# A change to a kernel

A Trainium2 kernel in raw Bass. Each change is traced through the code before it is run; then its result is given, and at the end why.

## The inputs

From the reference program:

~~~python
D_MODEL = 1024
BATCH = 1
SEQ = 512
DEPTH = 2
CHUNK = 64
MIX_WIDTH = D_MODEL
ATT_HEADS = 8
ATT_HEAD_DIM = 64
ATT_WIDTH = ATT_HEADS * ATT_HEAD_DIM
LEFT_CHUNKS = 8
BAND = (LEFT_CHUNKS + 1) * CHUNK
REL_CLIP = 256
RET_HEADS = 4
RET_HEAD_DIM = 128
RET_WIDTH = RET_HEADS * RET_HEAD_DIM
SPLIT_WIDTHS = (ATT_WIDTH, ATT_WIDTH, ATT_WIDTH, ATT_WIDTH,
                RET_WIDTH, RET_WIDTH, RET_WIDTH, RET_WIDTH)
IN_WIDTH = sum(SPLIT_WIDTHS)
EPS = 1e-6
ROPE_BASE = 10000.0
NEG_INF = -1e30
N_A = DEPTH // 2
N_B = DEPTH - N_A
N_HEADS = 16
HEAD_DIM = D_MODEL // N_HEADS
D_FF = 2816
CONV_WIDTH = 31
Q_BLOCK = 128
RMS_EPS = 1e-6
LN_EPS = 1e-5
HALF_STEP = 0.5
_drawn_inputs = setup_inputs
def setup_inputs(seed=0):
    out = dict(first_inputs(seed))
    for name, value in second_inputs(seed + 1).items():
        if name != "x":
            out[name + "_2"] = value
    return out
def setup_inputs(seed=0):
    import zlib
    import numpy as np
    out = dict(_drawn_inputs(seed))
    spreads = {}
    factors = {'rel_bias': 6.923,
     'ffn1_norm_2': 4.979,
     'mix_norm_2': 4.387,
     'ffn2_norm_2': 5.97,
     'conv_b_pw1_2': 26.036,
     'conv_b_dw_2': 20.044,
     'conv_ln_g_2': 16.39,
     'conv_ln_b_2': 32.674,
     'conv_b_pw2_2': 22.935,
     'kv_norm_2': 17.345,
     'final_norm_2': 8.742}
    for name, (base, spread) in spreads.items():
        noise = np.random.default_rng([zlib.crc32(name.encode()), seed]).standard_normal(out[name].shape)
        drawn = base * np.exp(spread * noise) if base else spread * noise
        out[name] = __import__('jax').numpy.asarray(drawn.astype(out[name].dtype))
    for name, factor in factors.items():
        out[name] = (out[name] * factor).astype(out[name].dtype)
    return out
~~~

## The kernel

This version passes the check below. Parts that the changes do not touch are left out, as marked.

~~~python
import math
import numpy as np
import concourse.bass as bass
from concourse import mybir
P = 128
DEPTH = 2
D_MODEL = 1024
SEQ = 512
KD = D_MODEL // P
ST = SEQ // P
ATT_HEADS, ATT_DIM = 8, 64
ATT_PAIRS = ATT_HEADS // 2
BAND_CHUNK = 64
REL_CLIP = 256
RET_HEADS, RET_DIM = 4, 128
# ... lines 16 to 19 left out
KF_HALF = KF // 2
# ... lines 21 to 41 left out
CHUNK = 16 * P
DOWN_CHUNK = KF_HALF * P
ROW = SEQ * 4
VECS = [
    ("norm0", KD), ("norm1", KD), ("final_gain", KD),
    ("ffn1_norm0", KD), ("ffn1_norm1", KD), ("mix_norm0", KD), ("mix_norm1", KD),
    ("ffn2_norm0", KD), ("ffn2_norm1", KD), ("kv_norm", KD), ("final_norm", KD),
# ... lines 49 to 59 left out
    def inc(self, instruction, by=1):
# ... lines 61 to 64 left out
class Loop:
# ... lines 66 to 68 left out
        self.before = {t: t.count for t in self.per}
# ... lines 70 to 74 left out
    def __exit__(self, *error):
        if error[0] is None:
            for t, m in self.per.items():
                assert t.count - self.before[t] == m, (t.count - self.before[t], m)
                t.count, t.offset = self.before[t] + (self.end - self.start) * m, 0
# ... lines 80 to 85 stand in the diff
                 slice(3 * QUARTER, CHUNK)]
HEAD_FIRST_OF = {(0, 0): 1, (0, 1): 2, (4, 0): 3}
ATT_UNITS = ATT_PAIRS * ST
RET_PRODUCTS = 8 * 2 * KD
LEAD, SHARE = 4, 7
# ... lines 91 to 96 left out
SB_STEPS = [[(0, 0)]]
# ... lines 98 to 106 left out
PIECES = 4
SB_HIGHS = {6: 0, 8: 1, 9: 2, 10: 3, 12: 4, 13: 5, 15: 6, 16: 7, 18: 8, 19: 9, 21: 10, 22: 11}
SB_LOWS = {i + 1: n for i, n in SB_HIGHS.items()}
def plan():
# ... lines 111 to 114 left out
    def ffn(n):
        return [(f"up{n}", KF, KF // 2), (f"down{n}", 2 * KD, 0)]
    order += ffn(0) + [("pw1", 8, 4), ("pw2", 4, 0)] + ffn(1) + [("k", 4, 2), ("v0", 2, 0), ("v1", 2, 0)]
    order += ffn(2) + [("q", 4, 0), ("o", 4, 0)] + ffn(3)
    first, uses, c, u = {}, {}, 0, 0
    for name, chunks, used in order:
        first[name], uses[name] = c, u
        c, u = c + chunks, u + used
    first["end"] = c
    return order, first, uses
def build(nc, x_t, positions, vecs_d, bias_d, decay_d, w_feat, w_tok, w_out, w_up, w_down, w_pw1, w_pw2,
# ... lines 126 to 128 left out
    order, first, uses = plan()
# ... lines 130 to 140 left out
    tmp = sb_rows("tmp", [P, 6, SEQ])
    sq_sum = sb("sq_sum", [P, SEQ])
    rms_b = sb("rms_b", [P, SEQ])
# ... lines 144 to 153 left out
    rms_t = small[:, 0:4]
# ... lines 155 to 165 left out
    zeros = small[:, 44:48]
# ... lines 167 to 213 left out
    SECOND = SPAN[2]
# ... lines 215 to 233 left out
    ps = nc.alloc_psum_tensor("ps", [P, 8, SEQ], f32)
# ... lines 235 to 237 left out
    def semaphore(name):
        return nc.alloc_semaphore(name)
# ... lines 240 to 242 left out
    chunk_done = semaphore("chunk_done")
# ... lines 244 to 260 left out
    x_updated = semaphore("x_updated")
    x_split = semaphore("x_split")
    y_split = semaphore("y_split")
    squares_ready = semaphore("squares_ready")
    squares_summed = semaphore("squares_summed")
    sums_done = semaphore("sums_done")
    root_ready = semaphore("root_ready")
    square_t_ready = semaphore("square_t_ready")
# ... lines 269 to 274 stand in the diff
    v_ready = semaphore("v_ready")
    staged = semaphore("staged")
    tile_done = semaphore("tile_done")
    x_gained = semaphore("x_gained")
    scores_done = semaphore("scores_done")
# ... lines 280 to 335 left out
    norm_no = {n: i for i, n in enumerate(
        ["att_in0", "att_in1", "final_gain", "up0", "pw1", "ln", "up1", "k", "q", "up3", "final"])}
    sum_no = {n: i - (i > norm_no["ln"]) for n, i in norm_no.items()}
    in_rows = ("pw1", "up1", "up3")
    turn_no = {n: i for i, n in enumerate(n for n in sum_no if n != "ln" and n not in in_rows)}
    updates = {"att_in1": 0, "final_gain": 8, "pw1": 16, "up1": 24, "k": 32, "q": 40, "up3": 48, "final": 56}
# ... lines 342 to 352 left out
    def col(name, j=0):
        return vecs[:, bass.ds(VCOL[name] + j, 1)]
    def sb_piece(n):
        name, c = (("q", 3), ("o", 0), ("o", 1))[n // PIECES]
        at = CHUNK // PIECES * (n % PIECES)
# ... lines 358 to 365 left out
    def _(sp):
        def stream(name, source, start=0, end=None):
            c0, w = first[name], width(name)
            def pair(i):
                for s in range(2):
                    if c0 or not isinstance(i, int) or i:
                        sp.wait_ge(lo_ready, c0 + 2 * i + s - 1)
                    sp.dma_start(raw[:, s, 0:w], source[2 * i + s, :, :]).then_inc(raw_full[s], 16)
# ... lines 374 to 380 left out
        def load_x(k):
            sp.dma_start(x[:, k, :], x_t[k, :, :]).then_inc(x_loaded[k], 16)
# ... lines 383 to 394 left out
        sp.dma_start(raw[:, 1, 0:CHUNK // 2], w_feat[0, 1, :, 0:CHUNK // 2]).then_inc(second_loaded, 16)
        sp.dma_start(raw[:, 1, CHUNK // 2:CHUNK], w_feat[0, 1, :, CHUNK // 2:CHUNK]).then_inc(raw_full[1], 16)
        sp.dma_start(vecs[:, KD:N_VECS], vecs_d[:, KD:N_VECS]).then_inc(vecs_loaded, 16)
# ... lines 398 to 400 left out
        def load_decay(half):
            heads = slice(2 * half, 2 * half + 2)
            sp.dma_start(decay[:, heads, :], decay_d[heads].rearrange("h p n -> p h n"))\
                .then_inc(decay_loaded[half], 16)
        for l in range(DEPTH):
            u0 = ATT_UNITS * l
            if l == 0:
                sp.dma_start(pos_raw[:, :], positions.partition_broadcast(P)).then_inc(pos_loaded, 16)
# ... lines 409 to 412 left out
            if l:
                sp.wait_ge(masked_ready, ST * RET_HEADS)
# ... lines 415 to 417 left out
            sp.wait_ge(scores_read, u0 + ST)
            load_bias(l, 2)
            stream(f"ret_v{l}", w_tok[l, 2:4])
            sp.wait_ge(scores_read, u0 + 2 * ST)
            load_bias(l, 3)
            stream(f"out{l}", w_out[l], 0, 1)
            sp.wait_ge(scores_read, u0 + 3 * ST)
            load_decay(0)
            sp.wait_ge(scores_read, u0 + 4 * ST)
# ... lines 427 to 431 left out
        for m, j in enumerate(CONV_ON_PE):
            if m == 2:
                stream("pw2", w_pw2, 0, 1)
            sp.wait_ge(conv_gated, m + 1)
            if m >= SHIFT_RING:
                sp.wait_ge(conv_done, m - SHIFT_RING + 1)
            for shift in range(SHIFTS):
                for b in range(SHIFTS):
                    sp.dma_start(shifted[CB * shift:CB * (shift + 1), m % SHIFT_RING, b, :],
# ... lines 441 to 447 left out
        sp.wait_ge(banks_free[0], uses["k"] + 2)
        sp.wait_ge(banks_free[1], uses["k"] + 2)
        sp.dma_start(k_spill, sb_k[:, :, :]).then_inc(spilled, 16)
# ... lines 451 to 453 left out
        sp.wait_ge(spilled, 32)
        sp.wait_ge(chunk_done, first["q"])
        sp.dma_start(sb_k[:, :, :], k_spill).then_inc(refilled, 16)
        sp.dma_start(sb_v[:, :, :], v_spill).then_inc(refilled, 16)
        stream("q", w_q, 1)
# ... lines 459 to 466 stand in the diff
    def _(pool):
        link = Tally(pool_link)
        def low_part(name, i, s):
            w = width(name)
            pool.wait_ge(hi_ready, first[name] + 2 * i + s + 1)
# ... lines 472 to 476 left out
        def low_parts(name, start=0):
# ... lines 478 to 480 left out
            elif name == "att_in0":
                pool.wait_ge(squares_summed, KD)
                for i in range(1, phase_chunks[name] // 2):
                    low_pair(name, i)
            elif phase_chunks[name] > 2:
# ... lines 486 to 498 left out
        for l in range(DEPTH):
# ... lines 500 to 504 left out
            pool.wait_ge(lo_ready, first[f"out{l}"] + 3)
            low_part(f"out{l}", 1, 1)
        for n in range(2):
            low_parts(f"up{n}")
            low_parts(f"down{n}")
            if n == 0:
                low_pair("pw1", 0)
                pool.wait_ge(chunk_done, first["pw1"])
                same = vecs[:, VCOL["same"]:VCOL["same"] + CB]
                for m in range(len(CONV_ON_PE)):
                    col0 = VCOL["w_shifted"] + TAP_GROUPS * SHIFTS * m
                    nc.gpsimd.tensor_tensor(
                        taps_diag[:, m, :, :, :].rearrange("p g b c -> p (g b) c"),
                        same.unsqueeze(1).to_broadcast([P, TAP_GROUPS * SHIFTS, CB]),
                        vecs[:, col0:col0 + TAP_GROUPS * SHIFTS].unsqueeze(2)
                        .to_broadcast([P, TAP_GROUPS * SHIFTS, CB]), ALU.mult).then_inc(diag_ready, 1)
                pool.wait_ge(conv_moved, 1)
                pool.wait_ge(conv_summed, 1)
                nc.gpsimd.tensor_tensor(conv_total, conv_out[:, CONV_ON_PE[0], :], conv_out[:, CONV_ON_DVE[0], :],
                                        ALU.add).then_inc(conv_total_made, 1)
                added = 1
                for on_pe, j in ((True, 1), (False, 1), (True, 2), (True, 3)):
# ... lines 527 to 529 left out
                    nc.gpsimd.tensor_tensor(conv_total, conv_total, part, ALU.add).then_inc(conv_total_made, 1)
                    added += 1
                pool.wait_ge(lo_ready, first["pw2"] + 2)
# ... lines 533 to 568 left out
                stage_sb(pair + 2, 0)
            if r == 2 and pair + 2 < SB_PAIRS:
                stage_sb(pair + 2, 2)
                stage_sb(pair + 2, 3)
        pool.wait_ge(lo_ready, first["o"] + 2)
# ... lines 574 to 579 stand in the diff
        def high_part(name, i, s, ahead=0):
            c = first[name] + 2 * i + s
            w = width(name)
            act.wait_ge(raw_full[s], 16 * (first[name] // 2 + i + 1))
            if first[name] or not isinstance(i, int) or i:
                act.wait_ge(chunk_done, c - 1)
            nc.scalar.activation(w_hi[:, s, 0:w], raw[:, s, 0:w], ACT.Copy).then_inc(hi_ready, 1)
        def norm_root(name):
            if name in in_rows:
                act.wait_ge(sums_done, sum_no[name] + 1)
                nc.scalar.activation(rms_b[:, :], ps[:, 7, :], ACT.Sqrt, scale=1.0 / D_MODEL, bias=eps_rms)\
                    .then_inc(root_ready, 1)
            else:
                root_of(name)
                row_of(name)
        def root_of(name):
            if name == "up0":
                act.wait_ge(square_t_ready, 1)
            else:
                act.wait_ge(sums_done, sum_no[name] + 1)
# ... lines 600 to 602 left out
        def row_of(name):
            act.wait_ge(rms_row_done, turn_no[name] + 1)
            nc.scalar.activation(rms_b[:, :], ps[:, 7, :], ACT.Copy).then_inc(rms_ready, 1)
        def layer(name, finish, norm=False, second_rounded=False):
            at = phase_names.index(name)
            following = phase_names[at + 1] if at + 1 < len(phase_names) else None
            pairs = phase_chunks[name] // 2
            def pair(i, last=False, first_pair=False):
# ... lines 611 to 621 left out
                elif not last:
                    high_part(name, i + 1, 0)
                elif following:
# ... lines 625 to 632 left out
            elif pairs == 3:
# ... lines 634 to 638 left out
        def square(norm, j, slot, apart=0):
            act.wait_ge(x_updated, updates[norm] + j + 1)
            act.wait_ge(squares_summed, KD * sum_no[norm] + j - apart)
            nc.scalar.activation(tmp[:, slot, :], x[:, j, :], ACT.Square).then_inc(squares_ready, 1)
        def squares_of_two(norm):
            def finish(i, s):
                square(norm, 4 * i + 2 * s, 4, 1 if i or s else 0)
                square(norm, 4 * i + 2 * s + 1, 5, 1)
# ... lines 647 to 653 stand in the diff
            def finish(i, s):
                for t in range(2):
                    tile = gates[:, tile0 + 2 * s + t, :]
                    act.wait_ge(gate_in, base_gate + 2 * s + t + 1)
                    nc.scalar.activation(tile, tile, ACT.Silu).then_inc(gate_out, 1)
            return finish
        def gate_in_place(name, func, bias_name=None):
            def finish(i, s):
                j = 2 * i + s
                act.wait_ge(gate_in, gates_before[name] + j + 1)
                bias_col = col(bias_name, KD + j) if bias_name else 0.0
                nc.scalar.activation(tmp[:, s, :], tmp[:, s, :], func, bias=bias_col).then_inc(gate_out, 1)
            return finish
        def values_by_token(name, target, bank=4):
            def finish(i, s):
                if s == 0:
                    return
                act.wait_ge(chunk_done, first[name] + 2)
                for t in range(ST):
                    ins = nc.scalar.activation(target[:, t, :], ps[:, bank + t, :], ACT.Copy,
                                               scale=rms_t[:, t:t + 1])
                ins.then_inc(v_ready, 1)
            return finish
        def round_x(j):
            act.wait_ge(x_loaded[j], 16)
            nc.scalar.activation(x_hi[:, j, :], x[:, j, :], ACT.Copy, scale=col("norm0", j)).then_inc(x_rounded, 1)
        def round_quarter(n):
# ... lines 681 to 684 left out
            nc.scalar.activation(w_hi[:, 0, HEAD_QUARTERS[n]], raw[:, 0, HEAD_QUARTERS[n]], ACT.Copy)\
# ... lines 686 to 704 left out
        nc.scalar.activation(w_hi[:, 1, 0:CHUNK // 2], raw[:, 1, 0:CHUNK // 2], ACT.Copy)\
# ... lines 706 to 709 left out
        for j in range(KD):
            if j >= 6:
                act.wait_ge(squares_summed, j - 5)
            nc.scalar.activation(tmp[:, j % 6, :], x[:, j, :], ACT.Square).then_inc(squares_ready, 1)
        act.wait_ge(vecs_loaded, 16)
        act.wait_ge(eps_made, 1)
        for l in range(DEPTH):
# ... lines 717 to 728 left out
            def att_exp(i, e):
                at, n = 2 * (i % 2) + e, P * (i % ST + 1)
# ... lines 731 to 734 left out
            def att_norm(i):
                at, n = 2 * (i % 2), P * (i % ST + 1)
# ... lines 737 to 741 left out
            def att_move(i, e):
# ... lines 743 to 746 left out
                nc.scalar.activation(prob(i, e)[:, 0:n], ps[:, 6, 0:n], ACT.Copy).then_inc(probs_moved, 1)
# ... lines 748 to 765 left out
            for i in range(RET_HEADS // 2):
                h0 = RET_HEADS * l + 2 * i
                for s in range(2):
                    act.wait_ge(ret_values, h0 + s + 1)
                    nc.scalar.activation(tmp[:, s, :], ps[:, 6 + s, :], ACT.Square).then_inc(ret_squares, 1)
# ... lines 771 to 775 left out
            if l == DEPTH - 1:
                high_part("up0", 0, 1)
                root_of("final_gain")
                for j in range(KD):
                    act.wait_ge(x_gained, j + 1)
                    act.wait_ge(squares_summed, KD * sum_no["up0"] + max(j - 1, 0))
                    nc.scalar.activation(tmp[:, 4 + j % 2, :], x[:, j, :], ACT.Square).then_inc(squares_ready, 1)
                act.wait_ge(squares_summed, KD * sum_no["up0"] + KD)
                act.wait_ge(rms_row_done, turn_no["final_gain"] + 1)
                nc.scalar.activation(gain_rms, ps[:, 7, :], ACT.Copy).then_inc(rms_ready, 1)
# ... lines 786 to 789 left out
        def conv_move(m):
            act.wait_ge(conv_done, m + 1)
            nc.scalar.activation(conv_out[:, CONV_ON_PE[m], :], ps[:, 4 + m % 2, :], ACT.Identity,
                                 bias=col("b_dw", CONV_ON_PE[m])).then_inc(conv_moved, 1)
# ... lines 794 to 802 left out
        for j in range(KD):
# ... lines 804 to 806 left out
            nc.scalar.activation(tmp[:, (4 + j) % LN_SLOTS, :], conv_out[:, j, :], ACT.Square)\
                .then_inc(squares_ready, 1)
# ... lines 809 to 812 left out
        for j in range(KD):
            act.wait_ge(ln_scaled, j + 1)
            nc.scalar.activation(conv_out[:, j, :], conv_out[:, j, :], ACT.Silu, scale=col("ln_g", j),
                                 bias=col("ln_b", j)).then_inc(ln_out, 1)
            act.wait_ge(ln_out, j + 1)
            nc.scalar.activation(ln_y_hi[:, j, :], conv_out[:, j, :], ACT.Copy).then_inc(ln_hi, 1)
# ... lines 819 to 821 left out
        for half in range(2):
# ... lines 823 to 830 left out
        def sb_weights(i, e):
# ... lines 832 to 834 left out
            if r == 0:
                at = SECOND if pair else 0
                if pair >= 2:
                    act.wait_ge(sb_values, 2 * (sb_step_of(pair - 2, 1) - 1) + e + 1)
                ins = nc.scalar.activation(stick_first[:, pair % 2, e, :], bank[:, at:at + P], ACT.Exp)
# ... lines 840 to 855 left out
        def sb_high(n):
            c, s, columns, last = sb_piece(n)
            if n % PIECES == 0:
                act.wait_ge(raw_full[s], 16 * (c // 2 + 1))
                act.wait_ge(chunk_done, c - 1)
            nc.scalar.activation(w_hi[:, s, columns], raw[:, s, columns], ACT.Copy)\
                .then_inc(hi_ready if last else sb_high_pieces, 1)
        steps = len(SB_STEPS)
        for i in range(steps + 2):
# ... lines 865 to 868 left out
            for e in range(2):
                if i < steps:
                    sb_decay(i, e)
            weights_first = i + 1 not in Q_STEPS
            for e in range(2):
                if i >= 2 and not short_arguments:
                    sb_weights(i - 2, e)
                if i < steps and not weights_first:
                    sb_logs(i, e)
            for e in range(2):
                if i < steps and weights_first:
                    sb_logs(i, e)
            if i in SB_HIGHS:
                sb_high(SB_HIGHS[i])
# ... lines 883 to 888 stand in the diff
        def then(instruction):
            link.inc(instruction)
            dve.wait_ge(dve_link, link.now())
        def split(j, gain, count):
            g = col(gain, j)
# ... lines 894 to 897 left out
        def add_squares(norm, j, slot):
            dve.wait_ge(squares_ready, KD * norm_no[norm] + j + 1)
            dve.wait_ge(squares_summed, KD * sum_no[norm] + j)
            nc.vector.tensor_tensor(sq_sum[:, :], sq_sum[:, :], tmp[:, slot, :], ALU.add)\
                .then_inc(squares_summed, 1)
        def clear_sum(norm):
            n = sum_no[norm]
            if n:
                dve.wait_ge(sums_done, n)
                dve.wait_ge(squares_summed, KD * n)
            then(nc.vector.memset(sq_sum[:, :], 0.0))
        def invert_root(norm):
            n = sum_no[norm]
            dve.wait_ge(root_ready, n + 1)
            if norm in in_rows:
                nc.vector.reciprocal(rms_b[:, :], rms_b[:, :]).then_inc(rms_ready, 1)
            elif norm == "up0":
                then(nc.vector.reciprocal(root_t, root_t))
                nc.vector.tensor_tensor(rms_t, rms_p, root_t, ALU.mult).then_inc(rms_t_ready, 1)
            else:
                nc.vector.reciprocal(rms_t, root_t).then_inc(rms_t_ready, 1)
# ... lines 919 to 926 left out
        def scaled(name, target, tile0=0, factor=None):
            def body(i):
                for s in range(2):
                    dve.wait_ge(chunk_done, first[name] + 2 * i + s + 1)
                    for t in range(2):
                        out, src = target[:, tile0 + 4 * i + 2 * s + t, :], ps[:, 2 * s + t, :]
                        if factor is None:
                            ins = nc.vector.tensor_tensor(out, src, rms_b[:, :], ALU.mult)
                        else:
                            ins = nc.vector.scalar_tensor_tensor(out=out, in0=src, scalar=factor,
                                                                 in1=rms_b[:, :], op0=ALU.mult, op1=ALU.mult)
                    ins.then_inc(banks_free[s], 1)
            return body
        def gate_arguments(name, i, base_gate):
            for s in range(2):
                dve.wait_ge(chunk_done, first[name] + 2 * i + s + 1)
# ... lines 943 to 947 left out
        def wait_rms(norm):
            dve.wait_ge(rms_ready, sum_no[norm] + 1)
        def low(name, c):
            if name != "pw2" and c == 2:
                dve.wait_ge(lo_ready, first[name] + 2)
            dve.wait_ge(hi_ready, first[name] + c + 1)
            nc.vector.tensor_tensor(w_lo[:, c % 2, :], raw[:, c % 2, :], w_hi[:, c % 2, :].bitcast(f32),
                                    ALU.subtract).then_inc(lo_ready, 1)
        def update_two(name, norm, bias_name=None, split_gain=None, gain=None):
            clear_sum(norm)
            dve.wait_ge(x_split, KD * split_no["up0" if gain else norm])
            for c in range(4):
                dve.wait_ge(chunk_done, first[name] + c + 1)
                for t in range(2):
# ... lines 962 to 968 left out
                    ins.then_inc(x_updated, 1)
                if c == 0 and name.startswith("out"):
                    low(name, 2)
                for t in range(2):
                    j = 2 * c + t
                    dve.wait_ge(x_updated, updates[norm] + j + 1)
                    if gain:
                        add_squares(norm, j, 4 + t)
                        nc.vector.tensor_scalar(x[:, j, :], x[:, j, :], col(gain, j), None, ALU.mult)\
# ... lines 978 to 982 left out
            dve.wait_ge(x_updated, updates[norm] + KD)
        def feed_forward(n, norm, next_norm, next_split, next_gain):
            up, down = f"up{n}", f"down{n}"
# ... lines 986 to 991 left out
            def up_pair(i):
                for s in range(2):
                    j = 2 * i + s
                    dve.wait_ge(chunk_done, first[up] + j + 1)
                    dve.wait_ge(hidden_ready, h0 + j)
                    nc.vector.tensor_tensor(tmp[:, s, :], ps[:, 2 * s, :], rms_b[:, :], ALU.mult)\
                        .then_inc(gate_in, 1)
                    nc.vector.tensor_tensor(tmp[:, 2 + s, :], ps[:, 2 * s + 1, :], rms_b[:, :], ALU.mult)\
# ... lines 1000 to 1015 left out
            def tile(j, s):
                dve.wait_ge(chunk_done, first[down] + 2 * j + 2)
                nc.vector.scalar_tensor_tensor(out=x[:, j, :], in0=ps[:, 2 * s, :], scalar=0.5,
                                               in1=x[:, j, :], op0=ALU.mult, op1=ALU.add)\
                    .then_inc(x_updated, 1)
                if next_split:
                    dve.wait_ge(x_updated, updates[next_norm] + j + 1)
                    split(j, next_gain, x_split)
            last = next_norm == "final"
            with Loop(dve, 0, KD // 2 - last, {link: 2 if next_split else 0}) as i:
                for s in range(2):
                    tile(2 * i + s, s)
                    add_squares(next_norm, 2 * i + s, 4)
# ... lines 1029 to 1035 stand in the diff
        nc.vector.tensor_scalar(mask_r[:, :], upto[:, :], -MASK, None, ALU.mult)
        nc.vector.tensor_scalar(neg_upto[:, :], upto[:, :], -1.0, None, ALU.mult)
        nc.vector.tensor_scalar(neg_ones[:, :], ones[:, :], -1.0, None, ALU.mult)
        nc.vector.memset(eps_ln, LN_EPS)
        nc.vector.memset(zeros, 0.0)
# ... lines 1041 to 1045 left out
        nc.vector.tensor_scalar(x_hi[:, 0, :], x[:, 0, :], col("norm0", 0), None, ALU.mult).then_inc(first_rounded, 1)
        def low_of_x(j):
# ... lines 1048 to 1051 left out
            nc.vector.scalar_tensor_tensor(out=x_lo[:, j, :], in0=x[:, j, :], scalar=col("norm0", j),
# ... lines 1053 to 1077 left out
        second_low_part(slice(0, CHUNK // 2), second_low)
        dve.wait_ge(hi_ready, 2)
        dve.wait_ge(lo_ready, 1)
        second_low_part(slice(CHUNK // 2, CHUNK), lo_ready)
        for j in range(KD):
            dve.wait_ge(squares_ready, j + 1)
            dve.wait_ge(squares_summed, j)
            nc.vector.scalar_tensor_tensor(out=sq_sum[:, :], in0=sq_sum[:, :], scalar=1.0, in1=tmp[:, j % 6, :],
                                           op0=ALU.mult, op1=ALU.add).then_inc(squares_summed, 1)
        dve.wait_ge(vecs_loaded, 16)
        for l in range(DEPTH):
# ... lines 1089 to 1121 left out
            def att_biased(i):
# ... lines 1123 to 1133 left out
                at = 2 * (i % 2)
# ... lines 1135 to 1137 left out
            def att_inverted(i):
                at = 2 * (i % 2)
                dve.wait_ge(exp_done, 2 * (u0 + i) + 2)
                nc.vector.reciprocal(row_inv[:, at:at + 2], row_sum[:, at:at + 2]).then_inc(row_inverted, 1)
# ... lines 1142 to 1150 left out
            def ret_rotated(n):
                c, t, half = n // 2, n % 2, RET_DIM // 2
                s = c % 2
                if t:
                    dve.wait_ge(chunk_done, first[name] + c + 1)
# ... lines 1156 to 1164 left out
            def ret_gate(n):
                c, t = n // 2, n % 2
                s = c % 2
                if t:
                    dve.wait_ge(chunk_done, first[name] + c + 1)
# ... lines 1170 to 1230 left out
            else:
# ... lines 1232 to 1238 left out
                dve.wait_ge(sums_done, sum_no["up0"] + 1)
# ... lines 1240 to 1248 left out
        def gate(j):
            s = j % 2
            dve.wait_ge(chunk_done, first[name] + j + 1)
# ... lines 1252 to 1312 left out
        for j in range(LN_SINGLE, KD, 2):
            dve.wait_ge(squares_ready, KD * norm_no["ln"] + j + 2)
            two = tmp[:, (4 + j) % LN_SLOTS, :]
            nc.vector.tensor_tensor(two, two, tmp[:, (5 + j) % LN_SLOTS, :], ALU.add).then_inc(ln_pairs, 1)
# ... lines 1317 to 1335 left out
        for half in range(2):
            dve.wait_ge(chunk_done, first["v1"] + half + 1)
# ... lines 1338 to 1342 left out
        def sb_query(t):
            if t < 2:
                dve.wait_ge(chunk_done, first["q"] + 1)
            elif t % 2:
                dve.wait_ge(chunk_done, first["q"] + t // 2 + 1)
# ... lines 1348 to 1372 left out
        def sb_softplus(i, e):
            u, n = 2 * i + e, sb_width(i)
            dve.wait_ge(sb_log, u + 1)
            nc.vector.scalar_tensor_tensor(out=tmp[:, u % 6, 0:n], in0=ps[:, Z_BANK[u % 6], 0:n], scalar=0.0,
                                           in1=tmp[:, u % 6, 0:n], op0=ALU.max, op1=ALU.add)\
# ... lines 1378 to 1397 left out
        steps = len(SB_STEPS)
        for i in range(steps + 3):
# ... lines 1400 to 1403 left out
            if 1 <= i <= steps:
# ... lines 1405 to 1411 left out
            if i < steps:
                sb_absolute(i, 0)
                sb_absolute(i, 1)
            if 1 <= i <= steps and not beside:
# ... lines 1416 to 1421 left out
            if i in SB_LOWS:
                sb_low(SB_LOWS[i])
        sb_output(SB_PAIRS - 1)
        update_two("o", "up3", split_gain="ffn2_norm1")
# ... lines 1426 to 1432 stand in the diff
    def _(pe):
        def product(out, hi, lo, src_hi, src_lo, start, stop):
            nc.tensor.matmul(out, hi, src_hi, start=start, stop=False, skip_group_check=True)
            nc.tensor.matmul(out, hi, src_lo, start=False, stop=False, skip_group_check=True)
# ... lines 1437 to 1442 left out
        def rows_of(by_token, bank, done):
            for c in range(ST):
                ins = nc.tensor.matmul(ps[:, bank, P * c:P * (c + 1)],
                                       by_token[:, c:c + 1].to_broadcast([P, P]), ident[:, :],
                                       start=True, stop=True)
            ins.then_inc(done, 1)
        def norm_sums(norm):
            pe.wait_ge(squares_summed, KD * (sum_no[norm] + 1))
# ... lines 1451 to 1454 left out
        def norm_rows(norm):
            pe.wait_ge(rms_t_ready, turn_no[norm] + 1)
            rows_of(rms_t, 7, rms_row_done)
        def two_tiles(name, i, s, split_count=None, split_base=0, between={}, source=(x_hi, x_lo)):
# ... lines 1459 to 1461 left out
            pe.wait_ge(lo_ready, first[name] + 2 * i + s + 1)
            for k in range(KD):
                if split_count is not None:
                    pe.wait_ge(split_count, split_base + k + 1)
                for t in range(2):
                    at = (KD * t + k) * P
                    ins = product(ps[:, 2 * s + t, :], w_hi[:, s, at:at + P], w_lo[:, s, at:at + P],
                                  hi_of(k), lo_of(k), k == 0, k == KD - 1)
                if k == KD - 1:
                    ins.then_inc(chunk_done, 1)
                if k in between:
                    between[k]()
        def head_tiles():
            for n, (k, t) in enumerate(HEAD_ORDER):
                at = (KD * t + k) * P
                hi, lo = w_hi[:, 0, at:at + P], w_lo[:, 0, at:at + P]
# ... lines 1478 to 1493 left out
            ins.then_inc(chunk_done, 1)
        def second_tiles(sums, rows):
            pe.wait_ge(second_low, 1)
            for t in range(2):
                if t:
                    pe.wait_ge(lo_ready, 2)
                for k in range(KD):
                    at = (KD * t + k) * P
# ... lines 1502 to 1507 left out
            ins.then_inc(chunk_done, 1)
        def layer(name, norm=None, split_name=None, after_pair=None):
# ... lines 1510 to 1521 left out
            updated = updates.get("final_gain" if norm == "up0" else norm)
            two_a_chunk = norm in ("att_in1", "up0", "up1", "up3")
            def pair(i, first_pair=False):
                for s in range(2):
                    if not isinstance(uses[name] + i, int) or uses[name] + i:
                        pe.wait_ge(banks_free[s], uses[name] + i)
                    if first_pair and updated is not None:
                        pe.wait_ge(x_updated, updated + KD - (1 - s) * (2 if two_a_chunk else 1))
# ... lines 1530 to 1549 left out
        def values_layer(name, bank=4, freed=None):
            for half in range(2):
                pe.wait_ge(lo_ready, first[name] + half + 1)
                for kk in range(KD // 2):
                    k, at = KD // 2 * half + kk, SEQ * kk
# ... lines 1555 to 1561 left out
                ins.then_inc(chunk_done, 1)
        def normalised_tiles(name):
            pe.wait_ge(lo_ready, first[name] + 1)
# ... lines 1565 to 1577 left out
            ins.then_inc(chunk_done, 1)
        def out_layer(name, next_norm, source=(x_hi, x_lo), start=0):
            for c in range(start, 4):
                if c < 2:
                    pe.wait_ge(banks_free[c], uses[name])
                else:
                    pe.wait_ge(x_updated, updates[next_norm] + 2 * (c - 1))
# ... lines 1585 to 1590 left out
        def down_layer(n, next_norm):
            name = f"down{n}"
            hidden = hidden_before[f"up{n}"]
            def tiles(i, first_pair=False):
                for s in range(2):
                    if first_pair:
                        pe.wait_ge(banks_free[s], uses[name])
                    else:
                        pe.wait_ge(x_updated, updates[next_norm] + 2 * i + s - 1)
                    for half in range(2):
                        pe.wait_ge(lo_ready, first[name] + 4 * i + 2 * s + half + 1)
                        if first_pair and s == 0:
                            pe.wait_ge(hidden_ready, hidden + KF_HALF * (half + 1))
                        for kk in range(KF_HALF):
                            k, at = KF_HALF * half + kk, P * kk
                            ins = product(ps[:, 2 * s, :], w_hi[:, half, at:at + P], w_lo[:, half, at:at + P],
                                          hid_hi[:, k, :], hid_lo[:, k, :], k == 0, k == KF - 1)
                        ins.then_inc(chunk_done, 1)
# ... lines 1609 to 1614 left out
        for l in range(DEPTH):
            layer(f"att_in{l}", f"att_in{l}", f"att_in{l}")
            pe.wait_ge(rms_ready, sum_no[f"att_in{l}"] + 1)
            values_layer(f"att_v{l}")
            u0 = ATT_UNITS * l
            def ret_products(start, end):
                for n in range(start, end):
                    if n < 12 * KD:
                        name = f"ret_in{l}"
                        c, t, k = n // (2 * KD), n // KD % 2, n % KD
                        s, at = c % 2, KD * P * t + P * k
                        if n % (2 * KD) == 0:
                            pe.wait_ge(banks_free[s], uses[name] + c // 2)
                            pe.wait_ge(lo_ready, first[name] + c + 1)
                        ins = product(ps[:, 2 * s + t, :], w_hi[:, s, at:at + P], w_lo[:, s, at:at + P],
                                      x_hi[:, k, :], x_lo[:, k, :], k == 0, k == KD - 1)
                        if k == KD - 1:
                            ins.then_inc(chunk_done if t else tile_done, 1)
                    else:
                        name = f"ret_v{l}"
                        half, kk, t = n // (2 * KD) - 6, n // ST % ST, n % ST
                        k, at, tok = ST * half + kk, SEQ * kk, slice(P * t, P * (t + 1))
                        if n in (12 * KD, 12 * KD + 2):
                            pe.wait_ge(banks_free[t // 2], uses[f"ret_in{l}"] + 3)
                        if n % (2 * KD) == 0:
                            pe.wait_ge(lo_ready, first[name] + half + 1)
                        ins = product(ps[:, t, :], x_hi[:, k, tok], x_lo[:, k, tok],
                                      w_hi[:, half, at:at + SEQ], w_lo[:, half, at:at + SEQ], k == 0, k == KD - 1)
                        if n % (2 * KD) == 2 * KD - 1:
                            ins.then_inc(chunk_done, 1)
# ... lines 1645 to 1665 left out
            def att_values(i):
# ... lines 1667 to 1670 left out
                for kt in range(qt + 1):
                    for e in range(2):
                        rows, at = slice(ATT_DIM * e, ATT_DIM * (e + 1)), P * pair + ATT_DIM * e
# ... lines 1674 to 1692 left out
            def out_products(c, k):
                if k == 0:
                    pe.wait_ge(lo_ready, first[out] + c + 1)
                    pe.wait_ge(v_ready, v_no[f"ret_v{l}"] + 1)
                pe.wait_ge(y_split, KD * y_no[out] + k + 1)
                for t in range(2):
                    at = (KD * t + k) * P
                    ins = product(ps[:, 2 * c + t, :], w_hi[:, c, at:at + P], w_lo[:, c, at:at + P],
                                  y_hi[:, k, :], y_lo[:, k, :], k == 0, k == KD - 1)
                if k == KD - 1:
                    ins.then_inc(chunk_done, 1)
# ... lines 1704 to 1761 left out
        def keep_clock(columns, times=1):
            for _ in range(times):
                nc.tensor.matmul(ps[:, 3, 0:columns], ones[:, :], vecs[:, 0:columns], start=True, stop=True)
# ... lines 1765 to 1795 left out
        for n in range(LN_SUMS):
            j = n if n < LN_SINGLE else 2 * n - LN_SINGLE
            if n < LN_SINGLE:
                pe.wait_ge(squares_ready, KD * norm_no["ln"] + j + 1)
# ... lines 1800 to 1816 left out
        pe.wait_ge(rms_ready, sum_no["k"] + 1)
# ... lines 1818 to 1824 left out
        pe.wait_ge(x_updated, updates["q"] + KD - 1)
        two_tiles("q", 0, 0, x_split, KD * split_no["q"],
                  {KD - 2: lambda: norm_sums("q"), KD - 1: lambda: norm_rows("q")})
        def query_products(start, end):
            for n in range(start, end):
                c, t, k = 1 + n // (2 * KD), n // KD % 2, n % KD
                s, at = c % 2, (KD * t + k) * P
                if n % (2 * KD) == 0:
                    pe.wait_ge(lo_ready, first["q"] + c + 1)
# ... lines 1834 to 1837 left out
                if k == KD - 1:
                    ins.then_inc(chunk_done if t else tile_done, 1)
        query_products(0, KD)
        pe.wait_ge(rms_ready, sum_no["q"] + 1)
        pe.wait_ge(x_updated, updates["q"] + KD)
        pe.wait_ge(sb_q_ready, 2)
        def sb_scores(i):
            parts = SB_STEPS[i]
            if i >= 3:
                pe.wait_ge(sb_exp, 2 * (i - 3) + 2)
            for at, (pair, r) in zip((0, SECOND), parts):
                kt, st, n = ST - 1 - r, pair % 2, SPAN[r]
                keys = slice(P * kt, P * (kt + 1))
                if r == 0:
                    pe.wait_ge(staged, 2 * (pair + 1))
                for k_part, q_part in ((sb_qk_hi, sb_qk_hi), (sb_qk_hi, sb_qk_lo), (sb_qk_lo, sb_qk_hi)):
                    for e in range(2):
                        rows = slice(SB_DIM * e, SB_DIM * (e + 1))
                        nc.tensor.matmul(ps[:, Z_BANK[(2 * i + e) % 6], at:at + n], k_part[rows, st, 1, keys],
                                         q_part[rows, st, 0, P * kt:SEQ], start=k_part is q_part and at == 0,
                                         stop=False, skip_group_check=True)
            for e in range(2):
                bank = ps[:, Z_BANK[(2 * i + e) % 6], :]
                if len(parts) == 2:
                    out = bank.rearrange("p (b n) -> p b n", n=P)[:, 0:ST:ST - 1, :]
                    mask = mask_r[:, :].unsqueeze(1).to_broadcast([P, 2, P])
                else:
                    out, mask = bank[:, 0:P], mask_r[:, :]
                nc.tensor.matmul(out, ident_r[:, :], mask, start=False, stop=False, skip_group_check=True)\
                    .then_inc(sb_z, 1)
# ... lines 1868 to 1882 left out
        def sb_sums(i):
            pair, r = SB_STEPS[i][0]
            bank = VALUE_BANK[pair]
            def values(r, e, weights):
                kt, rows, column = ST - 1 - r, slice(SB_DIM * e, SB_DIM * (e + 1)), SB_DIM * (2 * pair + e)
# ... lines 1888 to 1898 left out
                pe.wait_ge(sb_exp, 2 * i + e + 1)
                values(r, e, stick[:, (2 * i + e) % 4, 0:SPAN[r]]).then_inc(sb_values, 1)
        steps = len(SB_STEPS)
        taken = KD
        for i in range(steps + 3):
# ... lines 1904 to 1913 stand in the diff
        layer("up3", "up3", "up3")
        down_layer(3, "final")
        pe.wait_ge(squares_summed, KD * sum_no["final"] + KD - 1)
# ... lines 1917 to 1927 stand in the diff
    import concourse.bacc as bacc
    from concourse.bass_utils import run_bass_kernel_spmd
    a = {k: np.asarray(v) for k, v in inputs.items()}
    def chunks(w, tiles):
        k, n = w.shape[0] // P, w.shape[1] // P
        return w.reshape(k, P, n // tiles, tiles, P).transpose(2, 1, 3, 0, 4).reshape(n // tiles, P, -1)
    def paired(w1, w2):
        k, n = w1.shape[0] // P, w1.shape[1] // P
        both = np.stack([w1.reshape(k, P, n, P), w2.reshape(k, P, n, P)])
# ... lines 1937 to 1940 left out
    def down(w):
# ... lines 1942 to 1948 left out
    for l in range(DEPTH):
        for f in ("ffn1", "ffn2"):
            up.append(paired(a[f"{f}_w_gate_2"][l], a[f"{f}_w_up_2"][l]))
            dn.append(down(a[f"{f}_w_down_2"][l]))
# ... lines 1953 to 1957 left out
    vecs = {
        "norm0": columns(a["norm_gain"][0]), "norm1": columns(a["norm_gain"][1]),
        "final_gain": columns(a["final_gain"]), "kv_norm": columns(a["kv_norm_2"]),
        "final_norm": columns(a["final_norm_2"]), "b_pw1": columns(a["conv_b_pw1_2"][0]),
# ... lines 1962 to 1966 left out
    wide = np.concatenate([a["conv_w_dw_2"][0], np.zeros((1, D_MODEL), np.float32)])
# ... lines 1968 to 1997 left out
~~~

## The check

Each version is built for the chip and then run in the instruction-level simulator with its race detector on. The run must end, and the outputs must be finite and agree with the reference within bounds. A version can fail by a data race, a semaphore race, a deadlock, NaN or inf, wrong values, a read of memory that it has not written, or a refusal by the build. The simulator fills memory that was never written with NaN and refuses most reads of bytes that still belong to an earlier tile.

## Change 1, to the kernel above

~~~diff
--- before.py
+++ after.py
@@ -80,6 +80,8 @@
         return self.fori.__exit__(*error)
 WARM_PRODUCTS = 11
 WAIT_COLUMNS = 256
+END_ON_POOL = 2
+END_STORES = (2, 3, 4, 0, 5, 6, 1, 7)
 QUARTER = CHUNK // 4
 HEAD_ORDER = [(0, 0), (1, 0), (0, 1), (1, 1)] + [(k, t) for k in range(2, KD) for t in range(2)]
 HEAD_QUARTERS = [slice(0, QUARTER), slice(2 * QUARTER, 3 * QUARTER), slice(QUARTER, 2 * QUARTER),
@@ -269,6 +271,10 @@
     rms_t_ready = semaphore("rms_t_ready")
     rms_row_done = semaphore("rms_row_done")
     rms_ready = semaphore("rms_ready")
+    end_half_updated = semaphore("end_half_updated")
+    end_half_squared = semaphore("end_half_squared")
+    end_gained = semaphore("end_gained")
+    end_scaled = semaphore("end_scaled")
     gate_in = semaphore("gate_in")
     gate_out = semaphore("gate_out")
     hidden_ready = semaphore("hidden_ready")
@@ -459,8 +465,11 @@
         stream("o", w_o)
         stream("up3", w_up[3])
         stream("down3", w_down[3])
-        for k in range(KD):
-            sp.wait_ge(x_updated, updates["final"] + KD + k + 1)
+        for k in END_STORES:
+            if k < END_ON_POOL:
+                sp.wait_ge(end_scaled, k + 1)
+            else:
+                sp.wait_ge(x_updated, updates["final"] + KD + k - END_ON_POOL + 1)
             sp.dma_start(out_t[k, :, :], x[:, k, :]).then_inc(stored, 16)
         sp.wait_ge(stored, 16 * KD)
     @block.gpsimd
@@ -574,6 +583,10 @@
         low_parts("o", 1)
         low_parts("up3")
         low_parts("down3")
+        pool.wait_ge(end_gained, END_ON_POOL)
+        pool.wait_ge(rms_ready, sum_no["final"] + 1)
+        for k in range(END_ON_POOL):
+            nc.gpsimd.tensor_tensor(x[:, k, :], x[:, k, :], rms_b[:, :], ALU.mult).then_inc(end_scaled, 1)
     @block.scalar
     def _(act):
         link = Tally(act_link)
@@ -647,7 +660,14 @@
             return finish
         def squares_of_down(norm):
             def finish(i, s):
-                if s:
+                if s and norm == "final" and isinstance(i, int) and i == KD - 1:
+                    act.wait_ge(squares_summed, KD * sum_no[norm] + i)
+                    for half, updated, squared in ((0, end_half_updated, end_half_squared),
+                                                   (1, x_updated, squares_ready)):
+                        at = slice(SEQ // 2 * half, SEQ // 2 * (half + 1))
+                        act.wait_ge(updated, 1 if half == 0 else updates[norm] + i + 1)
+                        nc.scalar.activation(tmp[:, 4, at], x[:, i, at], ACT.Square).then_inc(squared, 1)
+                elif s:
                     square(norm, i, 4)
             return finish
         def gates_to(name, tile0, base_gate):
@@ -883,6 +903,7 @@
         layer("o", squares_of_two("up3"), second_rounded=True)
         feed_forward(3, "final")
         root_of("final")
+        row_of("final")
     @block.vector
     def _(dve):
         link = Tally(dve_link)
@@ -1029,7 +1050,16 @@
             if last:
                 tile(KD - 2, 0)
                 add_squares(next_norm, KD - 2, 4)
-                tile(KD - 1, 1)
+                for k in range(END_ON_POOL):
+                    nc.vector.scalar_tensor_tensor(out=x[:, k, :], in0=x[:, k, :], scalar=col("final_norm", k),
+                                                   in1=zeros[:, 0:1].to_broadcast([P, SEQ]), op0=ALU.mult,
+                                                   op1=ALU.add).then_inc(end_gained, 1)
+                dve.wait_ge(chunk_done, first[down] + 2 * KD)
+                for half, updated in ((0, end_half_updated), (1, x_updated)):
+                    at = slice(SEQ // 2 * half, SEQ // 2 * (half + 1))
+                    nc.vector.scalar_tensor_tensor(out=x[:, KD - 1, at], in0=ps[:, 2, at], scalar=0.5,
+                                                   in1=x[:, KD - 1, at], op0=ALU.mult, op1=ALU.add)\
+                        .then_inc(updated, 1)
             dve.wait_ge(x_updated, updates[next_norm] + KD)
         dve.wait_ge(consts_made, 2)
         nc.vector.tensor_copy(ident_r[:, :], ident[:, :])
@@ -1426,7 +1456,7 @@
         feed_forward(3, "up3", "final", None, None)
         invert_root("final")
         dve.wait_ge(rms_row_done, turn_no["final"] + 1)
-        for j in range(KD):
+        for j in range(END_ON_POOL, KD):
             nc.vector.scalar_tensor_tensor(out=x[:, j, :], in0=x[:, j, :], scalar=col("final_norm", j),
                                            in1=ps[:, 7, :], op0=ALU.mult, op1=ALU.mult).then_inc(x_updated, 1)
     @block.tensor
@@ -1904,10 +1934,10 @@
             if i in Q_STEPS:
                 query_products(taken, taken + Q_STEPS[i])
                 taken += Q_STEPS[i]
+            if i < steps:
+                sb_scores(i)
             if 2 <= i < steps + 2:
                 sb_arguments(i - 2)
-            if i < steps:
-                sb_scores(i)
             if i >= 4:
                 sb_sums(i - 3)
         out_layer("o", "up3", (o_hi, o_lo))
@@ -1917,11 +1947,15 @@
         for c in range(ST):
             nc.tensor.matmul(ps[:, 6, c:c + 1], sq_sum[:, P * c:P * (c + 1)], ones[:, 0:1], start=c == 0, stop=False,
                              skip_group_check=True)
-        pe.wait_ge(squares_ready, KD * norm_no["final"] + KD)
         for c in range(ST):
+            if c == 0:
+                pe.wait_ge(end_half_squared, 1)
+            elif c == ST // 2:
+                pe.wait_ge(squares_ready, KD * norm_no["final"] + KD)
             ins = nc.tensor.matmul(ps[:, 6, c:c + 1], tmp[:, 4, P * c:P * (c + 1)], ones[:, 0:1], start=False,
                                    stop=True, skip_group_check=True)
         ins.then_inc(sums_done, 1)
+        keep_clock(SEQ, 2)
         norm_rows("final")
     block_cm.__exit__(None, None, None)
 def kernel(**inputs):
~~~

### Trace

1. Hunks in order.
   - Constants `END_ON_POOL = 2` and `END_STORES`.
   - Four semaphores.
   - SP stores are reordered and wait on `end_scaled` for k<2.
   - Pool multiplies `x[:,0]` and `x[:,1]` by `rms_b`.
   - ACT squares the last tile in halves of `tmp[:,4]`.
   - ACT adds `row_of("final")`, which reads bank 7 and writes `rms_b`.
   - DVE gains tiles 0 and 1 and updates tile 7 in halves from bank 2.
   - The final DVE loop starts at 2.
   - PE puts `sb_scores(i)` before `sb_arguments(i - 2)`.
   - The PE end sums wait in halves, and `keep_clock(SEQ, 2)` writes bank 3.

2. SP counts. `updates["final"]` is 56. The feed-forward brings `x_updated` to 64: six tiles in the Loop (i=0..2), tile 6, then the second half of tile 7. The final loop j=2..7 adds six, giving 70. SP waits for k=2 on 56+8+2-2+1=65, which is the j=2 increment. For k=7 it waits on 70, the last one. For k=0 and k=1 it waits on `end_scaled` 1 and 2. `END_STORES` names each of 0..7 once, so `stored` reaches 16*8. The counts agree.

3. DVE gain of tiles 0 and 1. Does ACT still read `x[:,0]` for its square? `add_squares(next_norm, KD - 2, 4)` has waited on `squares_ready` for seven squares, and ACT is strict FIFO, so the squares of tiles 0 and 1 are finished. Those squares began after `x_updated`, so DVE's own earlier writes had landed. PE does not read `x` itself, and since `next_split` is None, DVE makes no split of it here. The added operand `zeros[:, 0:1]` is written by `nc.vector.memset(zeros, 0.0)` near the start. A [P,1] slice broadcast to 512 gives matching shapes. All operands are SBUF on DVE. Whether any left-out line reuses columns 44:48 of `small` cannot be seen.

4. Tile 7 in halves. The old `tile(7, 1)` waited on `first[down] + 16`, and the new wait is `first[down] + 2 * KD`, also 16. The bank is 2*s=2 with s=1, as in `ps[:, 2, at]`. Half 0 covers columns 0:256 and increments `end_half_updated`. Half 1 covers 256:512 and increments `x_updated` to 64. The closing wait on 64 still holds DVE until half 1 lands, and half 0 is ahead of it on the same FIFO engine.

5. ACT squares. With i=7, s=1, ACT waits on `squares_summed` at 8*sum_no+7, reached by the add of tile 6, so slot 4 is free. Half 0 waits on 1 and half 1 on 56+7+1=64. ACT reads half 0 while DVE writes the other columns, so there is no overlap. Is this branch reached with an integer i? `isinstance(i, int) and i == KD - 1` needs the last pair outside the Loop. The `last=False` parameter with `elif not last` points that way, but the call itself is in left-out lines. `squares_ready` gains one for tile 7, as before.

6. PE sums. The `sq_sum` products put start at c=0 of bank 6. The Trainium skill's PSUM page says such a start clears the bits of the whole bank, so c=1..3 overwrite and the later start=False products add. The c=0 and c=1 products read `tmp` columns 0:256 after `end_half_squared` 1. The c=2 and c=3 products read 256:512 after `squares_ready` reaches its eighth. Each column has its writer before it. `sums_done` still sits on the last product.

7. `keep_clock(SEQ, 2)` writes `ps[:, 3, 0:512]`, exactly one bank of 2048 bytes. Who may still use bank 3? Its reader was the up3 pair, whose results feed `hidden_ready`, which `down_layer` awaited. Down3 uses banks 0 and 2, and ACT reads bank 6 at this point. The moving operand is `vecs[:, 0:512]`, so `N_VECS` must be at least 512. The visible norm names make 11*8=88 columns. The remaining entries are left out, so the width cannot be confirmed or refuted.

8. `row_of("final")`. `rms_row_done` at `turn_no["final"] + 1` comes from `norm_rows("final")`, which needs `rms_t_ready` from `invert_root`. That needs `root_ready` from `root_of("final")`, which ACT issues before `row_of`. There is no cycle. Old readers of `rms_b` are the DVE multiplies of up3. DVE's `x_updated` 64, which ACT has awaited, is later on that FIFO queue. `rms_ready` rises from `sum_no["final"]` to one more, and Pool waits on exactly that value.

9. Bank 7. ACT copies `ps[:, 7, :]` while the DVE final loop reads the same bank, both released by `rms_row_done`. Is that a conflict? The Trainium skill's PSUM page says two engines on one bank and quadrant collide on the chip even when both only read. No line orders these two reads. The check here is the simulator's race detector. Neither access changes the bytes, so there is no data race by the ordinary definition, although a bank-conflict rule that counts reads would catch it. This remains the main exposure.

10. Pool. It waits on `end_gained` 2 and `rms_ready`, then multiplies in place. All operands are SBUF, which satisfies the ban on PSUM. Each core works on its own partitions, and tiles 0 and 1 are disjoint. DVE's final loop no longer touches them. The result is (x*gain)*rms, the same product up to rounding.

11. The swap. At i=3, `sb_scores(3)` waits on `sb_exp` 2, that is step 0. ACT makes that in its iteration 2, from arguments of step 0, which PE issued in its iteration 2. At a middle i=8, `sb_exp` 12 covers step 5, whose arguments PE issued at i=7. The banks of step i are those of step i-3, while `sb_arguments(i - 2)` concerns step i-2, a different pair among the six. ACT's iteration i-1 holds decay(i-1), weights(i-3) and logs(i-1), none visibly needing arguments(i-2). Sums keep their place after both. For i=steps and beyond no scores run, so the order is unchanged. At r==0, scores wait on `staged`. The Pool waits inside `stage_sb` are left out, so a back dependence on arguments(i-2) is not visible.

12. Weighing. Counts, columns and orders of the end phase match, and no cycle shows in the swap. The riskiest new access is the ACT read of bank 7 beside DVE's read. It can lose only if the check counts read against read. The write nearest to danger, `rms_b`, is closed by `act.wait_ge(updated, ...)` at 64 and by `rms_row_done`. The width of `vecs` and the unseen staging waits are smaller doubts. The forecast is that the version should pass.

Verdict before the run: it passes the check (chance of passing: 77 in 100).

### Result

The version failed with a data race.

~~~text
PsumBankConflict: PSUM bank conflict (core 0): Activation READ(ps) and the earlier DVE READ(ps) both use PSUM bank 7, partitions 0-31, and nothing orders them: the earlier instruction is DVE instruction #1490 and engine Activation is only synchronized with DVE instructions through #1484.
Prior Instruction I-5738 : DVE TensorScalarPtr out=[dt.float32@x_set+3584:[[4096, 128], [1, 512]]] in=[dt.float32@x_set+3584:[[4096, 128], [1, 512]], dt.float32@vecs_set+87:[[577, 128], [1, 1]], dt.float32@ps_set+3584:[[4096, 128], [1, 512]]] op0=AluOpType.mult reverse0=False op1=AluOpType.mult reverse1=False apply_transpose=False is_tensor_scalar_addr=False is_scalar_tensor_tensor=True is_tensor_tensor_scan=False negate_second_output=False  update:S[x_updated]++1
Current Instruction I-3062 : ACT Activation wait:S[rms_row_done]>=7 out=[dt.float32@rms_b_set:[[512, 128], [1, 512]]] in=[dt.float32@ps_set+3584:[[4096, 128], [1, 512]], 0, 1, 0] func=ActivationFunctionType.Copy  update:S[rms_ready]++1
~~~

## Trying a fix

Step 9 found this. The message's DVE read is the j=7 instruction of the final loop (x offset 3584), #1490; ACT is synchronized only through #1484. ACT's read is `row_of("final")`, released by `rms_row_done` 7, as that loop was. Both use bank 7.

~~~diff
--- before.py
+++ after.py
@@ -1456,8 +1456,8 @@
         feed_forward(3, "up3", "final", None, None)
         invert_root("final")
-        dve.wait_ge(rms_row_done, turn_no["final"] + 1)
+        wait_rms("final")
         for j in range(END_ON_POOL, KD):
             nc.vector.scalar_tensor_tensor(out=x[:, j, :], in0=x[:, j, :], scalar=col("final_norm", j),
-                                           in1=ps[:, 7, :], op0=ALU.mult, op1=ALU.mult).then_inc(x_updated, 1)
+                                           in1=rms_b[:, :], op0=ALU.mult, op1=ALU.mult).then_inc(x_updated, 1)
     @block.tensor
     def _(pe):
~~~

The DVE loop now reads the SBUF copy `rms_b` after `rms_ready` reaches 10, the count Pool already awaits, so ACT alone reads bank 7. ACT's copy waits only on PE's rows, which need `invert_root`, issued earlier on DVE, so no cycle arises. Values and `x_updated` counts stay the same, and DVE and Pool only read `rms_b`. A hidden fault in the Pool product or the stores is the small remaining risk. Chance of passing: 93 in 100.

The patched version passed the check.

The run confirms that the version passes with the DVE loop and Pool both reading `rms_b`; it was not run on a chip. The patch cures the fault, since only ACT now reads bank 7 after `norm_rows("final")`. It gives up the overlap of DVE's products with ACT's copy, as DVE now waits for `rms_ready`. The rest of the change stays. No other printed place needs mending.

## Why change 1 failed

Two engines may not use one PSUM bank on the same 32-partition quadrant unordered, reads against reads included, by the checker and the Trainium skill's PSUM page. Before the change ACT ended with `root_of("final")`, so DVE alone read the final rows.

A chip would be harmed where the reads overlap: status 1004 and mostly wrong data for colliding readers. One semaphore releases both, so overlap is likely (not run).

The trace in hindsight. Step 9 went wrong in its conclusion, not in its facts. It named both reads, cited the collision rule "even when both only read", and wrote that no line orders them. It then fell back on "the ordinary definition" of a data race. The run reports the unordered pair of reads as `PsumBankConflict` and counts it as a data race, so the pair was already a failure. Step 12 repeated the error by making the verdict hang on whether reads count.

Step 7's doubt about the width of `vecs` is settled by the message: `vecs_set` has a row step of 577, so `vecs[:, 0:512]` fits. The printed counts of steps 2, 4 and 5 (65, 70, 16, 64) recount correctly. The swap in step 11 and the `keep_clock` write to bank 3 in step 7 also stand in the patched version, which passed.

To carry over. When a change gives a second engine a read of a PSUM bank, list every access by another engine to that bank and quadrant, and find what orders it against the new read; two engines released by the same semaphore are not ordered by it. An unordered read beside a read is a conflict for this checker, and on the chip when they overlap.
